# Front phase: staging of the block-transposed b/k operands and of v, with the SBUF tiles around it rearranged

A Trainium2 kernel in Tile, reviewed for correctness before it was run.

## The reference

~~~python
import jax, jax.numpy as jnp
from jax import lax
import numpy as np
D_MODEL = 1024
BATCH = 1
SEQ = 128
DEPTH = 1
DEC_BATCH = 1
DEC_SEQ = 1024
PAST_LEN = 128
GRID_W = 64
RWKV_WIDTH = D_MODEL // 2
HEAD_SIZE = 64
RWKV_HEADS = RWKV_WIDTH // HEAD_SIZE
CONV_WIDTH = D_MODEL - RWKV_WIDTH
CONV_GROUPS = 8
DECAY_LORA = 64
AAA_LORA = 64
GATE_LORA = 128
D_FF = 4 * D_MODEL
RWKV_SPLITS = (RWKV_WIDTH, RWKV_WIDTH, RWKV_WIDTH, DECAY_LORA, DECAY_LORA, AAA_LORA, AAA_LORA, GATE_LORA)
RWKV_OFFSETS = [int(o) for o in np.cumsum(RWKV_SPLITS)[:-1]]
RWKV_COLS = int(sum(RWKV_SPLITS))
IN_COLS = RWKV_COLS + 3 * CONV_WIDTH
NORM_EPS = 1e-6
GN_EPS = HEAD_SIZE * 1e-5
kernel_name = "hybrid_rwkv7_shortconv_diffusion_step"
def _rmsnorm(x, g):
    xf = x.astype(jnp.float32)
    y = xf * lax.rsqrt(jnp.mean(xf * xf, axis=-1, keepdims=True) + NORM_EPS)
    return (y * g.astype(jnp.float32)).astype(x.dtype)
def _neighbours(z, rows):
    b, l, ch = z.shape
    zg = z.reshape(b, 1, l, ch) if rows is None else z.reshape(b, rows, l // rows, ch)
    n = zg.shape[2]
    zp = jnp.pad(zg, ((0, 0), (0, 0), (1, 1), (0, 0)))
    prev = zp[:, :, :n].reshape(b, l, ch)
    nxt = zp[:, :, 2:].reshape(b, l, ch)
    return prev, nxt
def _rwkv_direction(k, wl, al, w0, w_w2, a0, w_a2, k_a):
    w = -jax.nn.softplus(-(w0 + jnp.tanh(wl) @ w_w2)) - 0.5
    decay = jnp.exp(-jnp.exp(w))
    a = jax.nn.sigmoid(a0 + al @ w_a2)
    k_dir = k * (1.0 + (a - 1.0) * k_a)
    return decay, a, k_dir
def _wkv7_scan(s0, r, w, k, v, kk, a, reverse):
    def step(s, inp):
        r_t, w_t, k_t, v_t, kk_t, a_t = inp
        sa = jnp.einsum('bhij,bhj->bhi', s, kk_t)
        s = (s * w_t[:, :, None, :]
             - sa[..., None] * (kk_t * a_t)[:, :, None, :]
             + v_t[..., None] * k_t[:, :, None, :])
        y = jnp.einsum('bhij,bhj->bhi', s, r_t)
        return s, y
    xs = tuple(jnp.swapaxes(t, 0, 1) for t in (r, w, k, v, kk, a))
    s, ys = lax.scan(step, s0, xs, reverse=reverse)
    return s, jnp.swapaxes(ys, 0, 1)
def _layer(x, mod, s_f0, s_b0, rows, norm1_g, w_in, mu_shift, w0_f, w_w2_f, w0_b, w_w2_b,
           a0_f, w_a2_f, a0_b, w_a2_b, w_g2, k_k, k_a, r_k, ln_x_w, ln_x_b,
           conv_w, conv_gain, w_out, norm2_g, w_ff1, w_ff2):
    b, l, _ = x.shape
    f32 = jnp.float32
    shift_a, scale_a, gate_a, shift_f, scale_f, gate_f = jnp.split(mod[:, None, :], 6, axis=-1)
    h = _rmsnorm(x, norm1_g) * (1 + scale_a) + shift_a
    z = h @ w_in
    z_rwkv = z[..., :RWKV_COLS].astype(f32)
    z_conv = z[..., RWKV_COLS:]
    prev, nxt = _neighbours(z_rwkv, rows)
    z_rwkv = z_rwkv + mu_shift * (0.5 * (prev + nxt) - z_rwkv)
    r, k, v, wl_f, wl_b, al_f, al_b, gl = jnp.split(z_rwkv, RWKV_OFFSETS, axis=-1)
    heads = lambda t: t.reshape(b, l, RWKV_HEADS, HEAD_SIZE)
    kk = heads(k * k_k)
    kk = kk * lax.rsqrt(jnp.sum(kk * kk, axis=-1, keepdims=True) + 1e-12)
    dec_f, a_f, k_f = _rwkv_direction(k, wl_f, al_f, w0_f, w_w2_f, a0_f, w_a2_f, k_a)
    dec_b, a_b, k_b = _rwkv_direction(k, wl_b, al_b, w0_b, w_w2_b, a0_b, w_a2_b, k_a)
    rh, vh, k_fh, k_bh = heads(r), heads(v), heads(k_f), heads(k_b)
    s_f, y_f = _wkv7_scan(s_f0.astype(f32), rh, heads(dec_f), k_fh, vh, kk, heads(a_f), reverse=False)
    s_b, y_b = _wkv7_scan(s_b0.astype(f32), rh, heads(dec_b), k_bh, vh, kk, heads(a_b), reverse=True)
    y = y_f + y_b
    y_mu = jnp.mean(y, axis=-1, keepdims=True)
    y_var = jnp.mean(jnp.square(y - y_mu), axis=-1, keepdims=True)
    yn = ((y - y_mu) * lax.rsqrt(y_var + GN_EPS)).reshape(b, l, RWKV_WIDTH) * ln_x_w + ln_x_b
    bonus = jnp.sum(rh * (k_fh + k_bh) * r_k, axis=-1, keepdims=True) * vh
    g = jax.nn.sigmoid(gl) @ w_g2
    o_rwkv = (yn + bonus.reshape(b, l, RWKV_WIDTH)) * g
    gate_b, gate_c, hc = jnp.split(z_conv, 3, axis=-1)
    u = gate_c * hc
    up, un = _neighbours(u, rows)
    o_conv = gate_b * (conv_w[0] * up + conv_w[1] * u + conv_w[2] * un)
    o_conv = _rmsnorm(o_conv, conv_gain)
    mix = jnp.concatenate([o_rwkv.astype(x.dtype), o_conv.astype(x.dtype)], axis=-1) @ w_out
    x = (x + gate_a * mix).astype(x.dtype)
    h = _rmsnorm(x, norm2_g) * (1 + scale_f) + shift_f
    f = jnp.square(jax.nn.relu(h @ w_ff1)) @ w_ff2
    x = (x + gate_f * f).astype(x.dtype)
    return x, s_f, s_b
def setup_inputs(seed: int = 0) -> dict:
    key = jax.random.key(seed)
    ks = iter(jax.random.split(key, 40))
    nrm = lambda shape, scale: scale * jax.random.normal(next(ks), shape, jnp.float32)
    L, D = DEPTH, D_MODEL
    st = (DEC_BATCH, L, RWKV_HEADS, HEAD_SIZE, HEAD_SIZE)
    return {
        "x_prompt": nrm((BATCH, SEQ, D), 1.0),
        "x_sample": nrm((DEC_BATCH, DEC_SEQ, D), 1.0),
        "c": nrm((DEC_BATCH, D), 1.0),
        "state_rwkv_fwd": nrm(st, 0.5),
        "state_rwkv_bwd": nrm(st, 0.5),
        "c_ctx": nrm((D,), 1.0),
        "w_mod": nrm((L, D, 6 * D), 0.5 * D ** -0.5),
        "b_mod": nrm((L, 6 * D), 0.02),
        "norm1_g": 1.0 + nrm((L, D), 0.02),
        "w_in": nrm((L, D, IN_COLS), D ** -0.5),
        "mu_shift": jax.random.uniform(next(ks), (L, RWKV_COLS), jnp.float32),
        "w0_f": -1.0 + nrm((L, RWKV_WIDTH), 0.5),
        "w_w2_f": nrm((L, DECAY_LORA, RWKV_WIDTH), 0.1 * DECAY_LORA ** -0.5),
        "w0_b": -1.0 + nrm((L, RWKV_WIDTH), 0.5),
        "w_w2_b": nrm((L, DECAY_LORA, RWKV_WIDTH), 0.1 * DECAY_LORA ** -0.5),
        "a0_f": nrm((L, RWKV_WIDTH), 0.1),
        "w_a2_f": nrm((L, AAA_LORA, RWKV_WIDTH), 0.5 * AAA_LORA ** -0.5),
        "a0_b": nrm((L, RWKV_WIDTH), 0.1),
        "w_a2_b": nrm((L, AAA_LORA, RWKV_WIDTH), 0.5 * AAA_LORA ** -0.5),
        "w_g2": nrm((L, GATE_LORA, RWKV_WIDTH), GATE_LORA ** -0.5),
        "k_k": 0.85 + nrm((L, RWKV_WIDTH), 0.02),
        "k_a": 1.0 + nrm((L, RWKV_WIDTH), 0.02),
        "r_k": nrm((L, RWKV_HEADS, HEAD_SIZE), 0.1),
        "ln_x_w": 1.0 + nrm((L, RWKV_WIDTH), 0.02),
        "ln_x_b": nrm((L, RWKV_WIDTH), 0.02),
        "conv_w": nrm((L, 3, CONV_WIDTH), 3 ** -0.5),
        "conv_gain": 1.0 + nrm((L, CONV_WIDTH), 0.02),
        "w_out": nrm((L, D, D), D ** -0.5),
        "norm2_g": 1.0 + nrm((L, D), 0.02),
        "w_ff1": nrm((L, D, D_FF), D ** -0.5),
        "w_ff2": nrm((L, D_FF, D), D_FF ** -0.5),
        "final_g": 1.0 + nrm((D,), 0.02),
    }
def reference(x_prompt, x_sample, c, state_rwkv_fwd, state_rwkv_bwd, c_ctx, w_mod, b_mod,
              norm1_g, w_in, mu_shift, w0_f, w_w2_f, w0_b, w_w2_b, a0_f, w_a2_f, a0_b, w_a2_b,
              w_g2, k_k, k_a, r_k, ln_x_w, ln_x_b, conv_w, conv_gain, w_out, norm2_g,
              w_ff1, w_ff2, final_g):
    rows = x_sample.shape[1] // GRID_W
    b_ctx = x_prompt.shape[0]
    zero_state = jnp.zeros((b_ctx, RWKV_HEADS, HEAD_SIZE, HEAD_SIZE), jnp.float32)
    x_ctx, x_lat = x_prompt, x_sample
    new_f, new_b = [], []
    for i in range(DEPTH):
        lw = dict(norm1_g=norm1_g[i], w_in=w_in[i], mu_shift=mu_shift[i],
                  w0_f=w0_f[i], w_w2_f=w_w2_f[i], w0_b=w0_b[i], w_w2_b=w_w2_b[i],
                  a0_f=a0_f[i], w_a2_f=w_a2_f[i], a0_b=a0_b[i], w_a2_b=w_a2_b[i],
                  w_g2=w_g2[i], k_k=k_k[i], k_a=k_a[i], r_k=r_k[i],
                  ln_x_w=ln_x_w[i], ln_x_b=ln_x_b[i], conv_w=conv_w[i], conv_gain=conv_gain[i],
                  w_out=w_out[i], norm2_g=norm2_g[i], w_ff1=w_ff1[i], w_ff2=w_ff2[i])
        mod_ctx = jnp.broadcast_to(jax.nn.silu(c_ctx) @ w_mod[i] + b_mod[i], (b_ctx, 6 * D_MODEL))
        x_ctx, s_f, s_b = _layer(x_ctx, mod_ctx, zero_state, zero_state, None, **lw)
        new_f.append(s_f)
        new_b.append(s_b)
        mod_lat = jax.nn.silu(c) @ w_mod[i] + b_mod[i]
        x_lat, _, _ = _layer(x_lat, mod_lat, state_rwkv_fwd[:, i], state_rwkv_bwd[:, i], rows, **lw)
    y_prompt = _rmsnorm(x_ctx, final_g)
    y_sample = _rmsnorm(x_lat, final_g)
    new_state_rwkv_fwd = jnp.stack(new_f, axis=1)
    new_state_rwkv_bwd = jnp.stack(new_b, axis=1)
    return (y_prompt, y_sample, new_state_rwkv_fwd, new_state_rwkv_bwd)
_first_inputs = setup_inputs
def setup_inputs(seed=0):
    import zlib
    import numpy as np
    out = dict(_first_inputs(seed))
    spreads = {}
    factors = {'state_rwkv_fwd': 8.0,
     'state_rwkv_bwd': 8.0,
     'w_w2_f': 3.286,
     'w_w2_b': 3.134,
     'k_k': 4.482,
     'ln_x_w': 8.0,
     'ln_x_b': 8.0,
     'conv_gain': 8.0,
     'norm2_g': 5.93,
     'final_g': 2.887}
    for name, (base, spread) in spreads.items():
        noise = np.random.default_rng([zlib.crc32(name.encode()), seed]).standard_normal(out[name].shape)
        drawn = base * np.exp(spread * noise) if base else spread * noise
        out[name] = __import__('jax').numpy.asarray(drawn.astype(out[name].dtype))
    for name, factor in factors.items():
        out[name] = (out[name] * factor).astype(out[name].dtype)
    return out
_narrow_inputs = setup_inputs
def setup_inputs(seed=0):
    out = dict(_narrow_inputs(seed))
    wider = {'k_k': 5.02, 'ln_x_w': 7.21, 'ln_x_b': 6.65, 'conv_gain': 3.77, 'final_g': 3.17}
    for name, times in wider.items():
        mean = out[name].mean()
        out[name] = (mean + times * (out[name] - mean)).astype(out[name].dtype)
    return out
_drawn_inputs = setup_inputs
def setup_inputs(seed=0):
    import zlib
    import numpy as np
    out = dict(_drawn_inputs(seed))
    spreads = {}
    factors = {}
    for name, (base, spread) in spreads.items():
        noise = np.random.default_rng([zlib.crc32(name.encode()), seed]).standard_normal(out[name].shape)
        drawn = base * np.exp(spread * noise) if base else spread * noise
        out[name] = __import__('jax').numpy.asarray(drawn.astype(out[name].dtype))
    for name, factor in factors.items():
        out[name] = (out[name] * factor).astype(out[name].dtype)
    return out
~~~

## The kernel before

This version passed the check below.

Parts that the change does not touch are left out, as marked.

~~~python
from contextlib import ExitStack
import concourse.bass as bass
import concourse.tile as tile
from concourse import mybir
from concourse._compat import with_exitstack
F32 = mybir.dt.float32
F32R = mybir.dt.float32r
F16 = mybir.dt.float16
AF = mybir.ActivationFunctionType
ALU = mybir.AluOpType
PSUM = bass.MemoryType.PSUM
DRAM = bass.MemoryType.DRAM
D = 1024
KD = D // 128
NT = 1152
TT = NT // 128
C = 64
NCH = NT // C
DFF = 4096
KAPPA = 0.6065306597126334
NN = 3
NW = NT // NN
class Order:
    HOP = {("pe", "dve"): 205.0, ("pe", "act"): 205.0, ("dve", "pe"): 145.0, ("act", "pe"): 175.0,
           ("act", "dve"): 150.0, ("dve", "act"): 130.0, ("act", "pool"): 170.0, ("pool", "dve"): 80.0,
           ("dve", "pool"): 150.0, ("pool", "act"): 110.0, ("pool", "pe"): 150.0}
    SLACK = 20.0
    GLUE = -1.0
    LOAD = 1290.0
    MODE = 110.0
    TICK, COLUMNS = 10240.0 / 3, 3000.0
# ... lines 32 to 118 left out
    def head(self, t):
        best, seen = None, set()
        for i, op in enumerate(t.ops[:32]):
            one = op[0] is not None and op[5] and len(op[5][4]) == 1
            if i and not one:
# ... lines 124 to 257 left out
):
# ... lines 259 to 276 left out
    TABLES = {AF.Ln: "ln", AF.Exp: "exp", AF.Tanh: "exp"}
# ... lines 278 to 286 left out
    ENG = {"dve": ve, "act": se, "pool": ge}
# ... lines 288 to 327 left out
    ALL_TILES = ((0, 0), (0, 1), (1, 0), (1, 1))
# ... lines 329 to 354 left out
    def tr(out, in_, identity):
        pe_op(out, in_, identity, lambda e: te.transpose(out=out, in_=in_, identity=identity), 1)
    def blocks_t(out, in_):
        od.emit([("dve", 69 + size(out) * 1.04)], [out], [in_], lambda e: ve.transpose(out=out, in_=in_))
    def dma(out, in_):
# ... lines 360 to 364 left out
    const = ctx.enter_context(tc.tile_pool(name="const", bufs=1))
    l_pool = ctx.enter_context(ExitStack())
    lp = l_pool.enter_context(tc.tile_pool(name="lora", bufs=1, side="right"))
    dram = ctx.enter_context(tc.tile_pool(name="dram", bufs=1, space=DRAM))
    p1 = ctx.enter_context(tc.tile_pool(name="p1", bufs=1))
    raws = [p1.tile([128, KD, 128], F32, name=f"raw{i}") for i in range(2)]
    w2s = [p1.tile([128, 2, KD, 128], F32R, name=f"w2_{i}") for i in range(2)]
    h_pool = ctx.enter_context(ExitStack())
    hT = h_pool.enter_context(tc.tile_pool(name="hT", bufs=1)).tile([128, 2, KD, NT], F32R, name="hT")
    sqs = h_pool.enter_context(tc.tile_pool(name="sqs", bufs=1)).tile([128, NT], F32, name="sqs")
    q_pool = ctx.enter_context(ExitStack())
    hp = q_pool.enter_context(tc.tile_pool(name="hp", bufs=1))
    fin_d = dram.tile([4, 2, 128, NT], F32, name="fin_d")
    qr_d = dram.tile([4, 2, 128, NCH, 2 * C], F32, name="qr_d")
    kb_d = dram.tile([4, 2, 128, NCH, 2 * C], F32, name="kb_d")
    kt_d = dram.tile([4, 2, 128, NCH, 2, C], F32, name="kt_d")
    v_d = dram.tile([4, 128, NCH, C], F32, name="v_d")
    o_d = dram.tile([8, 128, NT], F32, name="o_d")
    x1_d = dram.tile([TT, 128, D], F32, name="x1_d")
    gate_d = dram.tile([2, 2, D], F32, name="gate_d")
# ... lines 385 to 388 left out
    HALF = ((0, slice(0, 64)), (1, slice(64, 128)))
    psum = ctx.enter_context(ExitStack())
    banks = psum.enter_context(tc.tile_pool(name="banks", bufs=1, space=PSUM))
    psum.enter_context(tc.manual_schedule())
    bank_t = [banks.tile([128, 512], F32, name=f"bank{i}") for i in range(8)]
# ... lines 394 to 439 left out
    WARM = 4000.0
    ident = const.tile([128, 128], F32, name="ident")
# ... lines 442 to 444 left out
    sc_t = const.tile([128, KD, 32], F32, name="sc")
    fill(sc_t, 0.0)
    sc = sc_t[:, :, 0:2]
    sel = const.tile([128, 2], F32, name="sel")
# ... lines 449 to 451 left out
    eps = const.tile([128, 3], F32, name="eps")
# ... lines 453 to 455 left out
    one_half = const.tile([128, 1], F32, name="one_half")
    fill(one_half, 0.5)
    ident16 = const.tile([128, 128], F16, name="ident16")
    nident16 = const.tile([128, 128], F16, name="nident16")
    eye16 = lp.tile([128, C], F16, name="eye16")
    ones_blk = hp.tile([128, 128], F32, name="ones_blk")
    mean_blk = lp.tile([128, 128], F32, name="mean_blk")
    ones_full = const.tile([128, 128], F32, name="ones_full")
    scan_m = hp.tile([128, 6, C + 1], F32, name="scan_m")
    wmask = lp.tile([128, 2, 128], F32, name="wmask")
    lmask = lp.tile([128, 2, 6, C], F16, name="lmask")
# ... lines 467 to 501 left out
    prm = const.tile([128, 160], F32, name="prm")
# ... lines 503 to 514 left out
    der = const.tile([128, 72], F32, name="der")
    modc = const.tile([128, 48, 2], F32, name="modc")
    s1 = const.tile([128, KD, 2], F32, name="s1")
    s2 = const.tile([128, KD, 2], F32, name="s2")
    lw_w = hp.tile([128, 512], F32, name="lw_w")
    lw_a = hp.tile([128, 512], F32, name="lw_a")
    lw_g = hp.tile([128, 512], F32, name="lw_g")
    zin = lp.tile([128, 4, 2, C], F32, name="zin")
    th_w = hp.tile([128, NT], F32, name="th_w")
    al_s = hp.tile([128, NT], F32, name="al_s")
    sg_s = hp.tile([128, NT], F32, name="sg_s")
# ... lines 526 to 534 left out
    def split_task():
        for i in range(2):
            dma(raws[i], w_in[0, :, blocks[i] * 128:(blocks[i] + 1) * 128].rearrange("(k p) c -> p k c", p=128))
        for i, cb in enumerate(blocks):
            if i >= 2:
                yield lambda: nproj[0] >= i - 1
# ... lines 541 to 563 left out
    with tc.tile_pool(name="p0w", bufs=1) as pw, tc.tile_pool(name="p0", bufs=1) as p0:
        wms = [pw.tile([128, KD, 256], F32, name=f"wm{i}") for i in range(4)]
        R0 = [pw.tile([128, 256], F32, name=f"R{i}") for i in range(2)]
        xs_t = [p0.tile([128, D], F32, name=f"xt{i}") for i in range(TT)]
        junk = hT[:, 1, KD - 1, 0:D]
        h32s = [sqs[:, 0:512], sqs[:, 512:D], p0.tile([128, 512], F32, name="h32")]
        prs = [p0.tile([128, 128], F32, name=f"pr{i}") for i in range(2)]
        zs = p0.tile([128, 4, 2, C], F32, name="zs")
        ss = p0.tile([128, 2, 16], F32, name="ss")
# ... lines 573 to 582 left out
            r0 = rows[groups[g][0][0]]
            cp(prm[:, r0:r0 + r], ps[:, 0:r], "dve")
            if g == 0:
                for w, nm in ((0, "c"), (1, "cctx")):
                    cv = prm[:, rows[nm]:rows[nm] + 8]
                    t = der[:, 50:58] if w == 0 else der[:, 42:50]
                    act(t, cv, AF.Tanh, scale=0.5)
                    tsc(t, t, 0.5, ALU.mult, 0.5, ALU.add)
                    tt(sc[:, :, w], t, cv, ALU.mult)
                mark(ready, "sc")
            else:
                yield lambda: "sc" in ready
                r0 = rows["mu"]
                tsc(der[:, 0:15], prm[:, r0:r0 + 15], -1.0, ALU.mult, 1.0, ALU.add)
                tsc(der[:, 15:30], prm[:, r0:r0 + 15], 0.5, ALU.mult)
                r0 = rows["w0_f"]
                tsc(der[:, 30:46], prm[:, r0:r0 + 16], 0.5, ALU.mult)
                r0 = rows["ka"]
                tsc(der[:, 58:62], prm[:, r0:r0 + 4], 0.5, ALU.mult)
                tsc(der[:, 62:66], prm[:, r0:r0 + 4], -0.5, ALU.mult, 1.0, ALU.add)
                for t, f, b in ((lw_w, w_w2_f, w_w2_b), (lw_a, w_a2_f, w_a2_b)):
                    dma(t[0:64], f[0])
                    dma(t[64:128], b[0])
                dma(lw_g, w_g2[0])
        def zin_task():
            for d, st in ((0, st_f), (1, st_b)):
                dma(zs[:, :, d, :], st[0, 0].rearrange("(j h) v k -> (h v) j k", h=2))
            yield
            ps = ps_get([128, 4, 2, C])
            for j in range(4):
                for d in range(2):
                    for h, p in HALF:
                        mm(ps[p, j, d, :], zs[p, j, d, :], ident[p, p])
            cp(zin, ps)
        def x_task():
            for i in range(TT):
                dma(xs_t[i], x_rows(i))
            for a, b in ((0, 5), (5, 9)):
                for i in range(a, b):
                    act(junk, xs_t[i], AF.Square, accum_out=ss[:, 0, i:i + 1])
                act(ss[:, 1, a:b], ss[:, 0, a:b], AF.Ln, scale=1.0 / D, bias=eps[:, 2:3])
                act(ss[:, 1, a:b], ss[:, 1, a:b], AF.Exp, scale=-0.5)
                for i in range(a, b):
                    tsc(xs_t[i], xs_t[i], ss[:, 1, i:i + 1], ALU.mult, eng=("dve", "pool"))
                    mark(ready, ("x", i))
                yield
        def mod_in_task():
            order = [b for q in range(4) for b in (2 * q, 8 + 2 * q)]
            for i in range(4):
                dma(wms[i], w_cols(w_mod, order[i], 2))
            yield lambda: "sc" in ready
            r = rows["n1"]
            for i, b in enumerate(order):
                yield from mod_rows(wms[i % 4], R0[i % 2], b, 2)
                if i + 4 < 8:
                    dma(wms[i % 4], w_cols(w_mod, order[i + 4], 2))
                if b >= 8:
                    k = b - 8
                    n1b = prm[:, r + k:r + k + 2].unsqueeze(2).to_broadcast([128, 2, 2])
                    stt(s1[:, k:k + 2, :], modc[:, b:b + 2, :], 1.0, n1b, ALU.add, ALU.mult)
                    mark(ready, ("s1", k))
                    mark(ready, ("s1", k + 1))
        hdone = [0]
        def h_task(i0):
            h32 = h32s[i0]
            steps = [(k, lo, hi) for k in range(KD) for lo, hi in ((1, 5), (5, 9), (0, 1))]
            for k, lo, hi in steps[i0::3]:
                w, n = (1 if lo == 0 else 0), (hi - lo) * 128
                yield lambda: all(("x", i) in ready for i in range(lo, hi))
                ps = ps_get([128, 512])
                bank = hold(ps)
                for i in range(lo, hi):
                    tr(ps[:, (i - lo) * 128:(i - lo + 1) * 128], xs_t[i][:, k * 128:(k + 1) * 128], ident)
                yield lambda: ("s1", k) in ready
                lin(h32[:, 0:n], ps[:, 0:n], s1[:, k, w:w + 1], modc[:, k, w:w + 1])
                free(bank)
                sl = slice(lo * 128, hi * 128)
                cp(hT[:, 0, k, sl], h32[:, 0:n])
                tt(hT[:, 1, k, sl], h32[:, 0:n], hT[:, 0, k, sl].bitcast(F32), ALU.subtract)
            count(hdone)
        sp = [split_task(), None]
        od.run([(0, par_task(0)), (1, x_task()), (1, mod_in_task()), (2, h_task(0)), (2, h_task(1)), (2, h_task(2)),
                (3, par_task(1)), (3, part(sp, lambda: nsplit[0] >= 2)), (4, mask_task()), (5, zin_task()), (9, warm_task(lambda: hdone[0] == 3))])
    gm = lp.tile([128, 8, NCH], F32, name="gm")
    GROUPS = (1, 2, 0)
    TILES = [i for g in GROUPS for i in ((1, 2, 0) if g == 0 else range(3 * g, 3 * g + 3))]
    fs, ctx_f = q_pool, ctx.enter_context(ExitStack())
    if True:
        fw = fs.enter_context(tc.tile_pool(name="fw", bufs=1))
        wm = fw.tile([128, KD, 128], F32, name="wm")
        R1 = fw.tile([128, 128], F32, name="R1")
        gc, gr = fw.tile([128, 32], F32, name="gc"), fw.tile([32, 128], F32, name="gr")
        fz = fs.enter_context(tc.tile_pool(name="fz", bufs=1))
        def pads(pool, a, b, c):
            zp0[:] = [pool.tile([128, 130 + 4 * 66], F32, name=f"zp0_{i}") for i in range(a)]
            zpn[:] = [pool.tile([128, 6 * 66], F32, name=f"zpn_{i}") for i in range(b)]
            for z in zp0 + zpn:
                fill(z, 0.0)
            tmp[:] = [pool.tile([128, 6 * 66], F32, name=f"tmp{i}") for i in range(c)]
        zp0, zpn, tmp, zi, ti = [], [], [], [0, 0], [0]
        pads(fz, 2, 2, 3)
        def tl(name, shape, n, pool=None):
            return [(pool or fr).tile(shape, F32, name=f"{name}{i}") for i in range(n)]
        r_g, k_g = tl("r_g", [128, NW], 3, fz), tl("k_g", [128, NW], 3, fz)
        fr = fs.enter_context(tc.tile_pool(name="fr", bufs=1))
        v_g = tl("v_g", [128, NW], 3)
        vt_g = tl("vt_g", [128, 6, 2, 32], 2)
        kk_j = tl("kk_j", [128, NT], 1)[0]
        bt_g = tl("bt_g", [128, NW], 1)
        gl_g = tl("gl_g", [128, NW], 1)
        P_g = tl("P_g", [128, 6, C + 1], 2)
        Ep_g, En_g = tl("Ep_g", [128, 6, C + 1], 2), tl("En_g", [128, 6, C + 1], 2)
        a_g, kd_g = tl("a_g", [128, NW], 2), tl("kd_g", [128, NW], 2)
        qr_g, kb_g = tl("qr_g", [128, 6, 2, C], 2), tl("kb_g", [128, 6, 2, C], 2)
        cs_c = [fr.tile([128, 6 * 66], F32, name=f"cs{i}") for i in range(3)]
        oc_g = [fr.tile([128, NW], F32, name=f"oc{i}") for i in range(2)]
        got = {}
        done = {}
        def pad(n, bufs=None):
            a, b = (zp0, zpn) if bufs is None else bufs
            if n == 0:
                z = a[zi[0] % len(a)]
                zi[0] += 1
                lat = z[:, 130:].rearrange("p (r q) -> p r q", q=66)
                return z, [(z[:, 1:129], z[:, 0:128], z[:, 2:130], slice(0, 128), None),
                           (lat[:, :, 1:65], lat[:, :, 0:64], lat[:, :, 2:66], slice(128, NW), 4)]
            z = b[zi[1] % len(b)]
            zi[1] += 1
            lat = z.rearrange("p (r q) -> p r q", q=66)
            return z, [(lat[:, :, 1:65], lat[:, :, 0:64], lat[:, :, 2:66], slice(0, NW), 6)]
        def rsh(ap, q):
            return ap if q is None else ap.rearrange("p (r q) -> p r q", q=64)
        def temp():
            ti[0] += 1
            return tmp[ti[0] % len(tmp)]
        def shifted(cb, n, ps, out, leave):
            z, views = pad(n)
            for v, _, _, sl, q in views:
                cp(v, rsh(ps[:, sl], q))
            leave()
            t, s = temp(), temp()
            for v, pv, nx, sl, q in views:
                tsc(rsh(t[:, sl], q), v, dcol(cb), ALU.mult)
                tt(rsh(s[:, sl], q), pv, nx, ALU.add)
            stt(out, s[:, 0:NW], dcol(15 + cb), t[:, 0:NW], ALU.mult, ALU.add)
        ct_g = [None] * 3
        def take(cb, n, ps, leave):
            gs = slice(n * NW, (n + 1) * NW)
            if cb == 12:
                shifted(cb, n, ps, th_w[:, gs], leave)
                act(th_w[:, gs], th_w[:, gs], AF.Tanh)
            elif cb == 13:
                shifted(cb, n, ps, al_s[:, gs], leave)
            elif cb == 14:
                shifted(cb, n, ps, sg_s[:, gs], leave)
                act(sg_s[:, gs], sg_s[:, gs], AF.Tanh, scale=0.5)
                tsc(sg_s[:, gs], sg_s[:, gs], 0.5, ALU.mult, 0.5, ALU.add)
                mark(got, ("sg", n))
            elif cb < 12:
                w, j = cb // 4, cb % 4
                i = (3 * j + n) % 3
                shifted(cb, n, ps, v_g[i] if w == 2 else (r_g, k_g)[w][i], leave)
                mark(got, ("rkv"[w], j, n))
            elif cb < 19:
                i = cb - 15
                cvv, views = ct_g[n]
                oc = oc_g[n % 2]
                for v, _, _, sl, q in views:
                    tt(rsh(oc[:, sl], q), rsh(ps[:, sl], q), v, ALU.mult)
                leave()
                if i == 0:
                    act(sqs[:, gs], oc, AF.Square)
                else:
                    sq = temp()[:, 0:NW]
                    act(sq, oc, AF.Square)
                    tt(sqs[:, gs], sqs[:, gs], sq, ALU.add)
                dma(o_d[4 + i, :, gs], oc)
            elif cb < 23:
                cp(cs_c[n][:, 0:NW], ps)
                leave()
            else:
                i = cb - 23
                z, views = pad(n)
                for v, _, _, sl, q in views:
                    tt(v, rsh(ps[:, sl], q), rsh(cs_c[n][:, sl], q), ALU.mult)
                leave()
                wd = (130 + 4 * 66 if n == 0 else 6 * 66) - 2
                t = cs_c[n][:, 0:wd + 2]
                act(t[:, 1:1 + wd], z[:, 1:1 + wd], AF.Copy, scale=par("cw", 4 + i))
                stt(t[:, 1:1 + wd], z[:, 0:wd], par("cw", i), t[:, 1:1 + wd], ALU.mult, ALU.add)
                stt(t[:, 1:1 + wd], z[:, 2:2 + wd], par("cw", 8 + i), t[:, 1:1 + wd], ALU.mult, ALU.add)
                ct_g[n] = pad(n, ([t], [t]))
        takes, ntake, nlast = [], [0], [0]
        def proj_task(part):
            for i, cb in part:
                yield lambda: nsplit[0] > i
                w2 = w2s[i % 2]
                for n in range(NN):
# ... lines 781 to 812 left out
                    act(kk_j[:, gs], k_g[(3 * j + g) % 3], AF.Square, scale=par("kk", j))
                    ps = ps_get([128, NW])
                    mm(ps, ones_blk, kk_j[:, gs])
                    cp(kk_j[:, gs], ps)
                yield
                act(kk_j, kk_j, AF.Ln, bias=eps[:, 0:1])
                act(kk_j, kk_j, AF.Exp, scale=-0.5)
                tsc(kk_j, kk_j, 0.5, ALU.mult)
                for g in range(NN):
                    gs = slice(g * NW, (g + 1) * NW)
                    stt(kk_j[:, gs], k_g[(3 * j + g) % 3], par("kk", j), kk_j[:, gs], ALU.mult, ALU.mult)
                    mark(kk_done, (j, g))
                yield
        used = {}
        def use(q, *kinds):
            def f():
                for k in kinds:
                    used[k, q] = used.get((k, q), 0) + 1
                    if used[k, q] == {"r": 3, "k": 2, "v": 1}[k]:
                        done[k, q] = True
            od.post(f)
        gates = {}
        def gate_task():
            for j in range(4):
                cols = slice(128 * j, 128 * j + 128)
                for g in range(NN):
                    gs = slice(g * NW, (g + 1) * NW)
                    yield lambda: ("k", j, g) in got
                    for x, w, z in ((0, lw_w, th_w), (1, lw_a, al_s)):
                        yield lambda: (x, 0) not in gates and (x, 1) not in gates
                        pss = [ps_get([128, NW]) for d in range(2)]
                        bs = [hold(ps) for ps in pss]
                        for d in range(2):
                            pd = slice(64 * d, 64 * d + 64)
                            mm(pss[d], w[pd, cols], z[pd, gs])
                        for d in range(2):
                            mark(gates, (x, d), (pss[d], bs[d]))
        def turned(dst, src):
            for a in range(4):
                h, c = a // 2, a % 2
                for t in range(2):
                    r = 64 * h + 32 * t
                    dma(dst[r:r + 32, :, 32 * c:32 * c + 32], src[32 * a:32 * a + 32, :, t, :])
        def front_task(d):
            P, Ep, En = P_g[d], Ep_g[d], En_g[d]
            a, kd = a_g[d], kd_g[d]
            def v3(t):
                return t.rearrange("p (c t) -> p c t", t=C)
            for j in range(4):
                for g in range(NN):
                    gs = slice(g * NW, (g + 1) * NW)
                    q = 3 * j + g
                    r, k = r_g[q % 3], k_g[q % 3]
                    yield lambda: (0, d) in gates
                    ps, bank = gates[0, d]
                    act(P[:, :, 1:65], ps.rearrange("p (c t) -> p c t", t=C), AF.Tanh,
                        scale=0.5, bias=dcol(30 + 4 * d + j))
                    free(bank)
                    flag(gates.pop, (0, d))
                    lin(P[:, :, 1:65], P[:, :, 1:65], one_half, one_half)
                    fill(P[:, :, 0:1], 0.0)
                    yield lambda: (1, d) in gates
                    ps, bank = gates[1, d]
                    act(a, ps, AF.Tanh, scale=0.5, bias=dcol(38 + 4 * d + j))
                    free(bank)
                    flag(gates.pop, (1, d))
                    fl = "p c t -> p (c t)"
                    scan(P.rearrange(fl), scan_m.rearrange(fl), P.rearrange(fl))
                    act(Ep, P, AF.Exp, scale=-KAPPA)
                    act(En, P, AF.Exp, scale=KAPPA)
                    yield lambda: q < 1 or ("kd", q - 1) in done
                    lin(kd, a, dcol(58 + j), dcol(62 + j))
                    tt(kd, kd, k, ALU.mult)
                    mark(kd_done, (j, g, d))
                    cp(gm[:, 2 * j + d, 6 * g:6 * g + 6], Ep[:, :, 64], "act")
                    if d == 0:
                        eq, er, es = Ep[:, :, 0:64], Ep[:, :, 1:65], En[:, :, 1:65]
                    else:
                        eq, er, es = En[:, :, 1:65], En[:, :, 0:64], Ep[:, :, 0:64]
                    yield lambda: ("r", j, g) in got and (j, g) in kk_done
                    qr, kb = qr_g[d], kb_g[d]
                    stt(a, a, 1.0, kk_j[:, gs], ALU.add, ALU.mult)
                    tt(qr[:, :, 1, :], v3(r), er, ALU.mult)
                    stt(qr[:, :, 0, :], v3(kk_j[:, gs]), 2.0, eq, ALU.mult, ALU.mult)
                    count(kk_used, (j, g))
                    tt(kb[:, :, 1, :], v3(kd), es, ALU.mult)
                    tt(kb[:, :, 0, :], v3(a), es, ALU.mult)
                    use(q, "r", "k")
                    cs = slice(6 * g, 6 * g + 6)
                    dma(qr_d[j, d, :, cs, :], qr.rearrange("p c a t -> p c (a t)"))
                    dma(kb_d[j, d, :, cs, :], kb.rearrange("p c a t -> p c (a t)"))
                    for x, t in enumerate((Ep, En)):
                        t = t.rearrange(fl)[:, 0:NW]
                        blocks_t(t, kb[:, :, x, :])
                        turned(kt_d[j, d, :, cs, x, :], t.rearrange("p (c h k) -> p c h k", h=2, k=32))
        def value_task():
            for j in range(4):
                for g in range(NN):
                    gs = slice(g * NW, (g + 1) * NW)
                    q = 3 * j + g
                    yield lambda: (j, g, 0) in kd_done and (j, g, 1) in kd_done
                    t = bt_g[0]
                    tt(t, kd_g[0], kd_g[1], ALU.add)
                    mark(done, ("kd", q))
                    yield lambda: ("r", j, g) in got
                    stt(t, r_g[q % 3], par("rk", j), t, ALU.mult, ALU.mult)
                    use(q, "r")
                    yield lambda: ("v", j, g) in got
                    v, vt = v_g[q % 3], vt_g[q % 2]
                    blocks_t(vt.rearrange("p c h k -> p (c h k)"), v)
                    turned(v_d[j, :, 6 * g:6 * g + 6, :], vt)
                    ps = ps_get([128, NW])
                    mm(ps, ones_blk, t)
                    tt(t, ps, v, ALU.mult)
                    use(q, "v")
                    yield lambda: ("sg", g) in got
                    ps = ps_get([128, NW])
                    mm(ps, lw_g[:, 128 * j:128 * j + 128], sg_s[:, gs])
                    mul(gl_g[0], ps, par("lnw", j))
                    stt(t, t, par("lnb", j), ps, ALU.add, ALU.mult)
                    dma(fin_d[j, 0, :, gs], gl_g[0])
                    dma(fin_d[j, 1, :, gs], t)
        PACE1 = 8000.0
        def mod_task():
            order = list(range(16, 48))
            t = od.free["pe"]
            for i, b in enumerate(order):
                dma(wm, w_cols(w_mod, b))
                yield
                od.wait(t + i * PACE1)
                yield from mod_rows(wm, R1, b, 1)
            for g, b in ((0, 16), (1, 40)):
                cp(gc[:, 16 * g:16 * g + 16].rearrange("p (w b) -> p w b", b=8),
                   modc[:, b:b + 8, :].rearrange("p b w -> p w b"))
            yield
            ps = ps_get([128, 128])[0:32]
            tr(ps, gc, ident)
            cp(gr, ps)
            dma(gate_d.rearrange("g w (b q) -> (g w b) q", q=128), gr)
            r = rows["n2"]
            n2b = prm[:, r:r + 8].unsqueeze(2).to_broadcast([128, 8, 2])
            stt(s2, modc[:, 32:40, :], 1.0, n2b, ALU.add, ALU.mult)
        numbered = list(enumerate(blocks))
        od.run([(0, part(sp, lambda: False)), (1, gate_task(), 4), (1, front_task(0), 0), (1, front_task(1), 0), (0, kk_task()),
                (2, value_task(), 2), (3, proj_task(numbered), 2), (1, take_task(81), 0), (2, mod_task(), 2),
                (9, warm_task(lambda: nproj[0] >= 2))])
        fs.close()
        rb = ctx_f.enter_context(tc.tile_pool(name="rb", bufs=1))
        both_tables()
        NSLOT, NWORK, NB, NU = 5, 4, 2, NCH // 2
        NX = 2 * NB
        SWAP = ((HALF[0][1], HALF[1][1]), (HALF[1][1], HALF[0][1]))
        class Box:
            pass
        def sb(name, shape, dt=F32):
            return rb.tile(shape, dt, name=name)
        y_t = [sb(f"y{i}", [128, NCH, C]) for i in range(2)]
        f1_g = [sb(f"f1{i}", [128, NW]) for i in range(3)]
        fg_g = [sb(f"fg{i}", [128, NW]) for i in range(3)]
        u0s = [sb(f"u0{i}", [128, 2, C]) for i in range(2)]
        zts = [sb(f"zt{i}", [128, 2, C]) for i in range(2)]
        slots = []
        for i in range(NSLOT):
            S = Box()
            S.G = sb(f"G{i}", [128, NX, 2, 128])
            S.qr = sb(f"qr{i}", [128, NX, 128])
            S.V = sb(f"V{i}", [128, NX, C])
            S.Z = sb(f"Z{i}", [128, NX, C])
            S.bk, S.bkT = sb(f"bk{i}", [128, NX, 128]), sb(f"bkT{i}", [128, NX, 2, C])
            slots.append(S)
        for S in slots:
            S.nS, S.U = S.bk[:, :, 0:C], S.bk[:, :, C:2 * C]
        work = []
        for i in range(NWORK):
            W = Box()
            W.at = sb(f"at{i}", [128, NX, C], F16)
            W.Al = sb(f"Al{i}", [128, NX, C], F16)
            W.cur = [sb(f"cur{i}_{q}", [128, 2, NX, C], F16) for q in range(2)]
            W.P16 = sb(f"P16{i}", [128, NX, C], F16)
            work.append(W)
        fin_done = [0] * 4
        Qs = {}
        yseen = {}
        loaded = []
        queue = [(j, u) for j in range(4) for u in range(NU)]
        more = [len(queue)]
        def load_task():
            for n, (j, u) in enumerate(queue):
                yield lambda: len(slots) > 0
                Q = Box()
                Q.j, Q.u, Q.n = j, u, n
                Q.c0 = (NB * u, NCH - NB * u if u else 0)
                Q.S = slots.pop(0)
                S = Q.S
                for d in range(2):
                    cs, xs = slice(Q.c0[d], Q.c0[d] + NB), slice(NB * d, NB * d + NB)
                    dma(S.bk[:, xs, :], kb_d[j, d, :, cs, :])
                    dma(S.qr[:, xs, :], qr_d[j, d, :, cs, :])
                for d in range(2):
                    cs, xs = slice(Q.c0[d], Q.c0[d] + NB), slice(NB * d, NB * d + NB)
                    dma(S.V[:, xs, :], v_d[j, :, cs, :])
                    dma(S.bkT[:, xs], kt_d[j, d, :, cs])
                mark(Qs, (j, u), Q)
                flag(loaded.append, Q)
        def prep_worker(W):
            while True:
# ... lines 1019 to 1021 left out
                Q = loaded.pop(0)
# ... lines 1023 to 1113 left out
        def chain_step(Q, s, kind):
# ... lines 1115 to 1121 left out
            ps = ps_get([128, 2, C])
            for d, x in enumerate(at):
                both(lambda p, q: mm(ps[q, d, :], G[p, x, 1, 0:64], V[p, x, :], d == 0, False, skip_group_check=True))
            for d, x in enumerate(at):
                both(lambda p, q: mm(ps[q, d, :], qr[p, x, 0:64], Z[p, x, :], False, True, skip_group_check=True))
            cp(u0, ps)
# ... lines 1128 to 1134 left out
            ps = ps_get([128, 2, C])
            for d, x in enumerate(at):
                both(lambda p, q: mm(ps[p, d, :], S.nS[q, x, :], u0[q, d, :]))
            cp(U[:, sel, :], ps, "act")
# ... lines 1139 to 1141 left out
            ps = ps_get([128, 2, C])
            for d, x in enumerate(at):
                both(lambda p, q: mm(ps[p, d, :], bkT[p, x, 1, :], V[p, x, :], d == 0, False, skip_group_check=True))
            for d, x in enumerate(at):
                both(lambda p, q: mm(ps[p, d, :], bkT[p, x, 0, :], U[p, x, :], False, True, skip_group_check=True))
            if kind == "ctxend":
# ... lines 1148 to 1154 left out
                cp(zo, ps)
                for d, dst in enumerate((ns_f, ns_b)):
                    dma(dst[0, 0, 2 * j:2 * j + 2].rearrange("h v k -> (h v) k"), zo[:, d])
            else:
# ... lines 1159 to 1161 left out
                else:
                    Zn, to = Z, (s + 1, NX - 2 - s)
                for d, g in enumerate((gf, gb)):
                    stt(Zn[:, to[d], :], ps[:, d], gs[:, g:g + 1], zt[:, d], ALU.mult, ALU.add)
            yield
        def chain_task():
            for j in range(4):
                for u in range(NU):
                    yield lambda: (j, u, "prep") in Qs
                    Q = Qs[j, u]
                    Z = Q.S.Z
# ... lines 1173 to 1263 left out
        def o_task():
            yield lambda: "wo" in ready and fin_done[2] == 3
            for x, i in enumerate(TILES):
                sl = slice(i * 128, (i + 1) * 128)
                o32, o2, rs = raws[x % 2], o2s[x % 3], sqs[:, sl]
# ... lines 1269 to 1278 left out
        def o3_task():
            for x, i in enumerate(TILES):
                sl = slice(i * 128, (i + 1) * 128)
                o32, o2 = raws[x % 2], o2s[x % 3]
# ... lines 1283 to 1286 left out
        def oproj_task(x, n):
# ... lines 1288 to 1292 left out
            for k in (4, 5, 6, 7, 0, 1, 2, 3):
                if k == 3:
                    yield lambda: ("o3", x) in ready
                for m, (a, b) in enumerate(((0, 0), (0, 1), (1, 0))):
                    mm(ps, o2[:, a, k, :], hT[:, b, k, n * 512:(n + 1) * 512], k == 4 and m == 0, k == 3 and m == 2)
                yield
            flag(outs.__setitem__, (x, n), (ps, bank))
            count(oproj, x)
        EARLY = 3
# ... lines 1302 to 1312 left out
    h2 = h2_pool.enter_context(tc.tile_pool(name="h2p", bufs=1, side="right")).tile([128, 2, KD, NT], F32R, name="h2")
# ... lines 1314 to 1317 left out
    NG = group_of[-1] + 1
# ... lines 1319 to 1321 left out
    def ffw_task():
        yield lambda: ("o3", TT - 2) in ready and oproj[TT - 3] == 2
        order = [(1, 0)] + [p for m in range(1, NB1) for p in ((1, m), (2, m - 1))] + [(2, NB1 - 1)]
        for x, (w, m) in enumerate(order):
            yield lambda: x < 2 or len(raw_f) > 2
            raw = raw_f[x % len(raw_f)]
# ... lines 1328 to 1354 left out
    AHEAD = [3]
    fp_s, ff1_s = [ffw_task(), None], [ff1_task(), None]
    with tc.tile_pool(name="p3", bufs=1) as p3:
        def tl3(name, shape, n, dt=F32):
            return [p3.tile(shape, dt, name=f"{name}{i}") for i in range(n)]
        mxs, xts, h3s = tl3("mx", [128, D], 2), tl3("x3", [128, D], 2), tl3("h3", [128, 4, 128], 2)
        ss3 = tl3("ss", [128, 2], 2)
        ga = p3.tile([128, D], F32, name="ga")
# ... lines 1363 to 1401 left out
    fa = ctx.enter_context(tc.tile_pool(name="fa", bufs=1))
    raw_f.append(fa.tile([128, D], F32, name="rf"))
    w2_f += [fa.tile([128, 2, D], F32R, name=f"w2f{i}") for i in range(3)]
    rls = [fa.tile([128, NW], F32, name=f"rl{i}") for i in range(2)]
    f1_f = [fa.tile([128, 2, NT], F32R, name=f"f1f{i}") for i in range(4)]
    fb = ctx.enter_context(tc.tile_pool(name="fb", bufs=1))
    sf = fb.tile([128, 2, 16], F32, name="sf")
    facc = fb.tile([128, TT, D], F32, name="facc")
# ... lines 1410 to 1454 left out
    def y_load_task():
        yield lambda: nff1[0] == NB1
        h2_pool.close()
        lt = ctx.enter_context(tc.tile_pool(name="late", bufs=1, side="right"))
        late[:] = [lt.tile([128, D], F32, name=f"late{i}") for i in range(12)]
        for w in range(2):
            dma(late[9 + w], gate_d[1, w:w + 1, :].to_broadcast([128, D]))
        dma(late[11], final_g.unsqueeze(0).to_broadcast([128, D]))
        for x, i in enumerate(TILES):
            dma(late[x], x1_d[i])
        mark(f1done, "late")
# ... lines 1466 to 1485 left out
_INS = ['x_prompt', 'x_sample', 'c', 'state_rwkv_fwd', 'state_rwkv_bwd', 'c_ctx', 'w_mod', 'b_mod',
# ... lines 1487 to 1489 left out
_OUTS = [((1, 128, 1024), 'float32'), ((1, 1024, 1024), 'float32'),
         ((1, 1, 8, 64, 64), 'float32'), ((1, 1, 8, 64, 64), 'float32')]
def kernel(**inputs):
# ... lines 1493 to 1499 left out
    for name in _INS:
        a = _np.ascontiguousarray(inputs[name])
        arrays[f"in_{name}_dram"] = a
        args.append(nc.dram_tensor(f"in_{name}_dram", a.shape, _mybir.dt.from_np(a.dtype), kind="ExternalInput").ap())
    for i, (shape, dtype) in enumerate(_OUTS):
        dt = _mybir.dt.from_np(_np.dtype(dtype))
        args.append(nc.dram_tensor(f"out_{i}_dram", shape, dt, kind="ExternalOutput").ap())
# ... lines 1507 to 1512 left out
~~~

## The change

The front phase builds, per direction, a `kb` tile holding the two chain operands and stores per-head transposes of both to `kt_d`. The change transposes the whole 768-column `kb` with one vector instruction into a dedicated tile `kt_g` and sends it out with eight DMAs, where two transposes and sixteen DMAs were used before. `Ep` and `En` then no longer serve as transpose scratch, so the next group's exponentials need not wait for those stores. Room comes from a single `vt_g` buffer and from letting `gr` reuse the first 32 partitions of `R1`.

~~~diff
--- before.py
+++ after.py
@@ -670,9 +670,9 @@
     if True:
         fw = fs.enter_context(tc.tile_pool(name="fw", bufs=1))
         wm = fw.tile([128, KD, 128], F32, name="wm")
         R1 = fw.tile([128, 128], F32, name="R1")
-        gc, gr = fw.tile([128, 32], F32, name="gc"), fw.tile([32, 128], F32, name="gr")
+        gc, gr = fw.tile([128, 32], F32, name="gc"), R1[0:32]
         fz = fs.enter_context(tc.tile_pool(name="fz", bufs=1))
         def pads(pool, a, b, c):
             zp0[:] = [pool.tile([128, 130 + 4 * 66], F32, name=f"zp0_{i}") for i in range(a)]
             zpn[:] = [pool.tile([128, 6 * 66], F32, name=f"zpn_{i}") for i in range(b)]
@@ -685,9 +685,10 @@
             return [(pool or fr).tile(shape, F32, name=f"{name}{i}") for i in range(n)]
         r_g, k_g = tl("r_g", [128, NW], 3, fz), tl("k_g", [128, NW], 3, fz)
         fr = fs.enter_context(tc.tile_pool(name="fr", bufs=1))
         v_g = tl("v_g", [128, NW], 3)
-        vt_g = tl("vt_g", [128, 6, 2, 32], 2)
+        vt_g = tl("vt_g", [128, 6, 2, 32], 1)
+        kt_g = tl("kt_g", [128, 12, 2, 32], 1)
         kk_j = tl("kk_j", [128, NT], 1)[0]
         bt_g = tl("bt_g", [128, NW], 1)
         gl_g = tl("gl_g", [128, NW], 1)
         P_g = tl("P_g", [128, 6, C + 1], 2)
@@ -900,12 +901,11 @@
                     use(q, "r", "k")
                     cs = slice(6 * g, 6 * g + 6)
                     dma(qr_d[j, d, :, cs, :], qr.rearrange("p c a t -> p c (a t)"))
                     dma(kb_d[j, d, :, cs, :], kb.rearrange("p c a t -> p c (a t)"))
-                    for x, t in enumerate((Ep, En)):
-                        t = t.rearrange(fl)[:, 0:NW]
-                        blocks_t(t, kb[:, :, x, :])
-                        turned(kt_d[j, d, :, cs, x, :], t.rearrange("p (c h k) -> p c h k", h=2, k=32))
+                    t = kt_g[0]
+                    blocks_t(t.rearrange("p c h k -> p (c h k)"), kb.rearrange("p c a t -> p (c a t)"))
+                    turned(kt_d[j, d, :, cs].rearrange("p c a k -> p (c a) k"), t)
         def value_task():
             for j in range(4):
                 for g in range(NN):
                     gs = slice(g * NW, (g + 1) * NW)
@@ -917,9 +917,9 @@
                     yield lambda: ("r", j, g) in got
                     stt(t, r_g[q % 3], par("rk", j), t, ALU.mult, ALU.mult)
                     use(q, "r")
                     yield lambda: ("v", j, g) in got
-                    v, vt = v_g[q % 3], vt_g[q % 2]
+                    v, vt = v_g[q % 3], vt_g[0]
                     blocks_t(vt.rearrange("p c h k -> p (c h k)"), v)
                     turned(v_d[j, :, 6 * g:6 * g + 6, :], vt)
                     ps = ps_get([128, NW])
                     mm(ps, ones_blk, t)
~~~

## The check

The check is the build for the chip, then a run in the instruction-level simulator with its race detector on. The run must end, and the outputs must be finite and agree with the reference within bounds. The ways it can end:

A. it passes
B. a data race: two accesses to the same memory (SBUF, PSUM or DRAM) that nothing orders, a PSUM bank conflict among them
C. a semaphore race: a wait that different increments can meet, or an increment or clear that is not ordered with a wait and can change what the wait sees
D. deadlock or hang: instructions wait on each other for ever, whether the build finds the cycle, the simulator stops, or the run times out
E. NaN or inf turns up in an output or on the way
F. wrong values: finite, but they differ from the reference by more than the check allows
G. a read of memory that was never written or still holds another tile's data, or an access out of bounds
H. the build refuses the kernel: no space, an operand or instruction that the hardware rules do not allow, or a check of the builder such as low-precision accumulation
I. the chip stops the program with an error

## The review, before the run

**Layout of the new transpose.** `kb` is [128, 6, 2, 64], so `"p c a t -> p (c a t)"` is 768 contiguous columns, or 24 blocks of 32. The 32x32 transpose gives `kt_g[32a+k, (c x), t, i] = kb[32a+i, c, x, 32t+k]`. `turned` writes `src[32a:32a+32, :, t, :]` to rows `64h+32t` and columns `32c`, which is the per-head transpose the old code made for each `x`.

On the DRAM side, `kt_d[j, d, :, cs]` has steps 128 for c and 64 for a. The merge `(c a)` is therefore regular, with 12 entries. Each DMA has [32, 12, 32] on both sides. The consumer `dma(S.bkT[:, xs], kt_d[j, d, :, cs])` is unchanged. Safe.

**Uninitialised reads.** Both halves of `kb` are written by the two `tt(kb...)` lines before `blocks_t`. All 768 columns of `kt_g` are written before any store. Safe.

**`Ep`/`En`.** They are now only read after the exponentials, so removing the overwrite drops hazards and adds none.

**`gr = R1[0:32]`.** `R1` is used by `mod_rows(wm, R1, b, 1)` and `gr` by `cp(gr, ps)`, both in `mod_task`. The copy comes after all 32 trips and nothing uses `R1` later. Rows 0 to 31 start at partition 0 and the shape [32, 128] is kept. Safe.

**`vt_g[0]`.** Only `value_task` touches it. The next `blocks_t` waits on the eight earlier stores, which costs time only.

**Space, per partition, rounded to 32 bytes.**
- The visible const tiles come to about 4096, `lp` 5824 with `gm`, `p1` 24576, `hT` 73728, `sqs` 4608 and `hp` 22048.
- The old `fw` is 5248, `fz` 20416 and `fr` 51072. The old total is about 211616.
- The change adds 3072 for `kt_g`, takes 1536 from `vt_g` and 512 from `gr`, a net of +1024, giving about 212640.
- The Trainium skill's SBUF page gives about 208 KiB usable, which is about 212,800. About 200 bytes remain.
- Without the `gr` alias the total would be 213152 and would not fit, so the alias looks sized to the limit. A hidden const tile of a few hundred bytes would break this.

**Least trusted place: `t = kt_g[0]` shared by `front_task(0)` and `front_task(1)`.** Every other working tile there is indexed by `d`. Sharing across tasks is elsewhere guarded explicitly, for instance `("kd", q - 1) in done` before `kd` is rewritten, and `count(kk_used, (j, g))`. No such guard exists for `kt_g`.

Tile orders accesses in the order they are emitted. The harmful emission order is transpose d=0, transpose d=1, then the stores of d=0, which would store the wrong direction in `kt_d`. That would give finite wrong values and no race report. Both tasks are fed together by `gate_task` and run nearly in step over 12 groups, so if the emitter can split the pair, it probably will.

What decides it is how `Order` emits DMAs, and that code is not shown. There is no `yield` between `blocks_t` and `turned`. `HOP` covers only pe, dve, act and pool, and `head` tests `op[0] is not None`. This suggests DMAs are not timed engine operations and are issued as soon as they head their task's queue, directly behind the transpose. In that case the nine operations stay together and the next transpose sees a proper write-after-read wait.

The bare `yield` after `dma(wm, ...)` and before `od.wait` shows that DMAs do sit in the task queue, so this suspicion is reduced but not closed.

**Deadlock.** Waits point only to earlier emitted instructions and the engines run in order. A vector transpose waiting on earlier stores makes no cycle.

**Races.** Accesses to `kt_g`, `R1` and `kt_d` go through tracked tiles. No manual semaphore is touched and no PSUM bank use changes.

**Numerics.** The transpose only moves fp32 data, with no new arithmetic.

Chances: A 59%, B 2%, C 1%, D 2%, E 1%, F 26%, G 2%, H 6%, I 1%.

Forecast: A

## The result

The version produced NaN or inf.

~~~text
NonfiniteError: dt.float32@y0_4720_set:[[1152, 128], [1, 384]]_acted has 4350 nonfinite elements, 8.85009765625%
~~~

## The repair

A later version passed the same check. Against the failing version:

~~~diff
--- before.py
+++ after.py
@@ -896,21 +896,23 @@
                     tt(qr[:, :, 1, :], v3(r), er, ALU.mult)
                     stt(qr[:, :, 0, :], v3(kk_j[:, gs]), 2.0, eq, ALU.mult, ALU.mult)
                     count(kk_used, (j, g))
                     tt(kb[:, :, 1, :], v3(kd), es, ALU.mult)
                     tt(kb[:, :, 0, :], v3(a), es, ALU.mult)
                     use(q, "r", "k")
                     cs = slice(6 * g, 6 * g + 6)
                     dma(qr_d[j, d, :, cs, :], qr.rearrange("p c a t -> p c (a t)"))
                     dma(kb_d[j, d, :, cs, :], kb.rearrange("p c a t -> p c (a t)"))
-                    t = kt_g[0]
+                    yield lambda: len(kt_g) > 0
+                    t = kt_g.pop()
                     blocks_t(t.rearrange("p c h k -> p (c h k)"), kb.rearrange("p c a t -> p (c a t)"))
                     turned(kt_d[j, d, :, cs].rearrange("p c a k -> p (c a) k"), t)
+                    flag(kt_g.append, t)
         def value_task():
             for j in range(4):
                 for g in range(NN):
                     gs = slice(g * NW, (g + 1) * NW)
                     q = 3 * j + g
                     yield lambda: (j, g, 0) in kd_done and (j, g, 1) in kd_done
                     t = bt_g[0]
                     tt(t, kd_g[0], kd_g[1], ALU.add)
                     mark(done, ("kd", q))
~~~

## Why

**The fault.** `kt_g = tl("kt_g", [128, 12, 2, 32], 1)` holds one tile, and both `front_task(0)` and `front_task(1)` take it with `t = kt_g[0]`. Nothing makes one task wait until the other has finished with that tile. The old scratch was private: `P, Ep, En = P_g[d], Ep_g[d], En_g[d]`.

The tasks are generators whose operations go to `Order`, which interleaves tasks at emission. Calls such as `od.post(f)` in `use` show that running the generator and emitting its operations are separate events. Having no `yield` between `blocks_t` and `turned` therefore does not keep the transpose and its eight stores together.

If one direction's transpose is emitted between the other's transpose and the last of its stores, the remaining stores send the wrong direction to `kt_d[j, d]`. Dependencies are tracked in emission order, so every access is ordered and no race is reported. `kt_g` has been written in full, so no unwritten read is reported either.

**From wrong direction to nonfinite.** The two directions carry opposite scalings: `es` is `En[:, :, 1:65]` for d=0 and `Ep[:, :, 0:64]` for d=1. `En` is exp(KAPPA·P), `Ep` is exp(-KAPPA·P), and P is a running sum of sigmoids over 64 steps.

With `w0` near -1, a sigmoid is about 0.27. P then reaches about 17, and exp(0.607·17) is about 3e4. A backward operand taken from the forward tile can be too large by the square of that, near 1e9.

These operands enter the chain through `bkT[p, x, 1, :]` and `bkT[p, x, 0, :]`, and the state they build feeds the next chunk's `u0` and `U`. Repeated growth of that kind over a sequence of chunks can pass the fp32 limit of 3.4e38. This estimate comes from the printed inputs and was not run.

The message names `y0`, one of the `y_t` tiles, over 128 rows by 384 columns. 4350 of 49152 elements is 8.85%, as printed, so only part of the region that the message covers was bad; it says nothing of the rest.

**The repair.** `yield lambda: len(kt_g) > 0` and `t = kt_g.pop()` give one task sole ownership. `flag(kt_g.append, t)` returns the tile behind the stores, as `flag(gates.pop, (0, d))` does for its PSUM entry. The other task cannot queue its transpose before then, so each transpose is emitted with its own stores before the next. This cures the order and hides nothing.

The repair keeps the single `vt_g`, `gr` in `R1[0:32]`, and the 12-entry layout of `kt_g` and `kt_d`. None of them caused the failure.

**Not settled.** The evidence does not show which group was overwritten, in which direction, or whether all eight stores or only some were affected.

## On a chip

By the code, a chip would do the same harm: the semaphores enforce the emitted order, so the stores would send the other direction's operands and the chain would compute wrong or nonfinite outputs. No chip run is shown, and this rests on the code and on the repair.

## The review in hindsight

The review found the right place. It named `t = kt_g[0]` shared by the two tasks as least trusted, noted the missing guard and wrote out the harmful order. It then forecast A.

The step that went wrong is "In that case the nine operations stay together". It took as likely that a DMA is emitted directly behind its transpose, inferring this from `HOP` and from `op[0] is not None` in `head`. Its next observation, that "DMAs do sit in the task queue", should have raised the suspicion rather than reduced it, since queued operations are what the scheduler can split. `flag`, `mark` and `od.post` are used at many hand-overs between tasks in the printed code, so a tile shared by two tasks without them stood out, and no proof that it was safe was at hand.

A second step was unchecked: the swap "would give finite wrong values". The `es` lines show that the two directions use exponentials of opposite sign. Putting numbers on that, and on the recurrence over chunks, would have moved weight from F to E, which got 1%.

## What to carry to other kernels

When a change replaces per-task scratch by one shared tile, look for an explicit hand-over between the tasks; adjacency in the source does not keep operations adjacent when a scheduler interleaves tasks. Automatic dependency tracking orders accesses as emitted, so a tile overwritten before its readers are emitted gives wrong data and no race report. Where the swapped data carry exponential scaling into a recurrence, count inf or NaN among the likely results, beside finite errors.
